# Loading of the constant tables and per-layer parameter vectors, rescheduled around the first layer's input projection

A Trainium2 kernel in Tile, reviewed for correctness before it was run.

## The reference

~~~python
import jax, jax.numpy as jnp
from jax import lax
import numpy as np
D_MODEL = 1024
BATCH = 1
SEQ = 512
DEPTH = 2
GRID_W = 64
CTX_LEN = 256
N_HEADS = 8
QK_NOPE = 64
QK_ROPE = 32
V_DIM = 64
Q_LORA = 256
KV_LORA = 128
ROPE_BASE = 10000.0
Q_BLOCK = 128
SGU_DIM = 256
SGU_HEADS = 4
CHUNK = 128
POOL_DIM = 256
POOL_WINDOWS = (2, 4, 8, 16)
N_POOL = len(POOL_WINDOWS)
POOL_GDIM = POOL_DIM // N_POOL
FOURIER_DIM = 256
FOURIER_HEADS = 4
ATTN_DIM = N_HEADS * V_DIM
MIX_DIM = ATTN_DIM + SGU_DIM + POOL_DIM + FOURIER_DIM
OFF_Q = 0
OFF_KV = OFF_Q + Q_LORA
OFF_KR = OFF_KV + KV_LORA
OFF_SGU = OFF_KR + QK_ROPE
OFF_POOL = OFF_SGU + 2 * SGU_DIM
OFF_FOURIER = OFF_POOL + POOL_DIM
IN_DIM = OFF_FOURIER + FOURIER_DIM
D_FF = ((8 * D_MODEL + 3 * 256 - 1) // (3 * 256)) * 256
LN_EPS = 1e-6
DEEPNORM_ALPHA = (2.0 * DEPTH) ** 0.25
DEEPNORM_BETA = (8.0 * DEPTH) ** -0.25
kernel_name = 'hybrid_parallel_mixer_dit'
def layer_norm(x, g, b):
    xf = x.astype(jnp.float32)
    mu = jnp.mean(xf, axis=-1, keepdims=True)
    var = jnp.mean(jnp.square(xf - mu), axis=-1, keepdims=True)
    return ((xf - mu) * lax.rsqrt(var + LN_EPS)).astype(x.dtype) * g + b
def rms_norm(x, g):
    xf = x.astype(jnp.float32)
    return (xf * lax.rsqrt(jnp.mean(jnp.square(xf), axis=-1, keepdims=True) + LN_EPS)).astype(x.dtype) * g
def axial_rope_angles(length):
    rows = length // GRID_W
    row = jnp.repeat(jnp.arange(rows), GRID_W).astype(jnp.float32)
    col = jnp.tile(jnp.arange(GRID_W), rows).astype(jnp.float32)
    n_freq = QK_ROPE // 4
    inv_freq = ROPE_BASE ** (-jnp.arange(n_freq, dtype=jnp.float32) / n_freq)
    return row[:, None] * inv_freq, col[:, None] * inv_freq
def rotate(x, ang):
    k = x.shape[-1] // 2
    x1, x2 = x[..., :k], x[..., k:]
    cos = jnp.cos(ang)[None, :, None, :].astype(x.dtype)
    sin = jnp.sin(ang)[None, :, None, :].astype(x.dtype)
    return jnp.concatenate([x1 * cos - x2 * sin, x1 * sin + x2 * cos], axis=-1)
def axial_rope(x, angles):
    ang_r, ang_c = angles
    half = x.shape[-1] // 2
    return jnp.concatenate([rotate(x[..., :half], ang_r), rotate(x[..., half:], ang_c)], axis=-1)
def mla_qkv(proj, q_norm, w_uq, kv_norm, w_uk, w_uv, angles):
    B, L, _ = proj.shape
    cq = rms_norm(proj[..., OFF_Q:OFF_KV], q_norm)
    ckv = rms_norm(proj[..., OFF_KV:OFF_KR], kv_norm)
    k_rope = proj[..., OFF_KR:OFF_SGU][:, :, None, :]
    q = (cq @ w_uq).reshape(B, L, N_HEADS, QK_NOPE + QK_ROPE)
    k_nope = (ckv @ w_uk).reshape(B, L, N_HEADS, QK_NOPE)
    v = (ckv @ w_uv).reshape(B, L, N_HEADS, V_DIM)
    q_nope, q_rope = q[..., :QK_NOPE], q[..., QK_NOPE:]
    if angles is not None:
        q_rope = axial_rope(q_rope, angles)
        k_rope = axial_rope(k_rope, angles)
    q = jnp.concatenate([q_nope, q_rope], axis=-1)
    k = jnp.concatenate([k_nope, jnp.broadcast_to(k_rope, (B, L, N_HEADS, QK_ROPE))], axis=-1)
    return q, k, v
def attend(q, k, v):
    s = jnp.einsum('bqhd,bkhd->bhqk', q, k).astype(jnp.float32) * (QK_NOPE + QK_ROPE) ** -0.5
    p = jax.nn.softmax(s, axis=-1).astype(v.dtype)
    return jnp.einsum('bhqk,bkhd->bqhd', p, v)
def blocked_attend(q, k, v):
    B, L, H, d = q.shape
    nb = L // Q_BLOCK
    qb = q.reshape(B, nb, Q_BLOCK, H, d).transpose(1, 0, 2, 3, 4)
    ob = lax.map(lambda qi: attend(qi, k, v), qb)
    return ob.transpose(1, 0, 2, 3, 4).reshape(B, L, H * V_DIM)
def spatial_gating(uv, g, b, w_s, b_s):
    B, L, _ = uv.shape
    u, v = uv[..., :SGU_DIM], uv[..., SGU_DIM:]
    v = layer_norm(v, g, b).reshape(B, L // CHUNK, CHUNK, SGU_HEADS, SGU_DIM // SGU_HEADS)
    mixed = jnp.einsum('gpq,bnqgc->bnpgc', w_s, v) + b_s.T[:, :, None]
    return u * mixed.reshape(B, L, SGU_DIM)
def multiscale_pool(p, w_pool, pool_scale):
    B, L, _ = p.shape
    cs = jnp.concatenate([jnp.zeros((B, 1, POOL_DIM), jnp.float32),
                          jnp.cumsum(p.astype(jnp.float32), axis=1)], axis=1)
    t = jnp.arange(L)
    outs = []
    for gi, w in enumerate(POOL_WINDOWS):
        lo = jnp.clip(t - w // 2, 0, L)
        hi = jnp.clip(t + w // 2, 0, L)
        seg = cs[:, :, gi * POOL_GDIM:(gi + 1) * POOL_GDIM]
        mean = (seg[:, hi] - seg[:, lo]) / (hi - lo).astype(jnp.float32)[None, :, None]
        tok = p[..., gi * POOL_GDIM:(gi + 1) * POOL_GDIM]
        outs.append((mean.astype(p.dtype) - tok) @ w_pool[gi])
    return jnp.concatenate(outs, axis=-1) * pool_scale
def fourier_mix(f, w_f):
    B, L, _ = f.shape
    fh = f.astype(jnp.float32).reshape(B, L, FOURIER_HEADS, FOURIER_DIM // FOURIER_HEADS)
    spec = jnp.fft.fft2(fh, axes=(1, 3), norm='ortho').real
    return spec.astype(f.dtype).reshape(B, L, FOURIER_DIM) @ w_f
def local_mixers(proj, sgu_g, sgu_b, w_s, b_s, w_pool, pool_scale, w_f):
    return jnp.concatenate([
        spatial_gating(proj[..., OFF_SGU:OFF_POOL], sgu_g, sgu_b, w_s, b_s),
        multiscale_pool(proj[..., OFF_POOL:OFF_FOURIER], w_pool, pool_scale),
        fourier_mix(proj[..., OFF_FOURIER:IN_DIM], w_f),
    ], axis=-1)
def residual_tail(x, mix, g1, sh2, sc2, g2, w_out, ln1g, ln1b, w1, w3, w2, ln2g, ln2b):
    x = layer_norm(DEEPNORM_ALPHA * x + g1 * (mix @ w_out), ln1g, ln1b)
    h = x * (1.0 + sc2) + sh2
    ffn = (jax.nn.silu(h @ w1) * (h @ w3)) @ w2
    return layer_norm(DEEPNORM_ALPHA * x + g2 * ffn, ln2g, ln2b)
def setup_inputs(seed: int = 0) -> dict:
    key = jax.random.key(seed)
    ks = jax.random.split(key, 32)
    f32 = jnp.float32
    def nrm(k, shape, scale):
        return jax.random.normal(k, shape, f32) * scale
    def gain(k, shape):
        return 1.0 + 0.02 * jax.random.normal(k, shape, f32)
    beta = DEEPNORM_BETA
    return {
        'x': nrm(ks[0], (BATCH, SEQ, D_MODEL), 1.0),
        'c': nrm(ks[1], (BATCH, D_MODEL), 1.0),
        'ctx': nrm(ks[2], (BATCH, CTX_LEN, D_MODEL), 1.0),
        'c_ctx': nrm(ks[3], (D_MODEL,), 1.0),
        'w_mod': nrm(ks[4], (DEPTH, D_MODEL, 6 * D_MODEL), 0.5 * D_MODEL ** -0.5),
        'b_mod': nrm(ks[5], (DEPTH, 6 * D_MODEL), 0.02),
        'w_in': nrm(ks[6], (DEPTH, D_MODEL, IN_DIM), D_MODEL ** -0.5),
        'q_norm': gain(ks[7], (DEPTH, Q_LORA)),
        'w_uq': nrm(ks[8], (DEPTH, Q_LORA, N_HEADS * (QK_NOPE + QK_ROPE)), Q_LORA ** -0.5),
        'kv_norm': gain(ks[9], (DEPTH, KV_LORA)),
        'w_uk': nrm(ks[10], (DEPTH, KV_LORA, N_HEADS * QK_NOPE), KV_LORA ** -0.5),
        'w_uv': nrm(ks[11], (DEPTH, KV_LORA, N_HEADS * V_DIM), KV_LORA ** -0.5),
        'sgu_ln_g': gain(ks[12], (DEPTH, SGU_DIM)),
        'sgu_ln_b': nrm(ks[13], (DEPTH, SGU_DIM), 0.02),
        'w_spatial': nrm(ks[14], (DEPTH, SGU_HEADS, CHUNK, CHUNK), CHUNK ** -0.5),
        'b_spatial': gain(ks[15], (DEPTH, SGU_HEADS, CHUNK)),
        'w_pool': nrm(ks[16], (DEPTH, N_POOL, POOL_GDIM, POOL_GDIM), POOL_GDIM ** -0.5),
        'pool_scale': gain(ks[17], (DEPTH, POOL_DIM)),
        'w_fourier': nrm(ks[18], (DEPTH, FOURIER_DIM, FOURIER_DIM), FOURIER_DIM ** -0.5),
        'w_out': nrm(ks[19], (DEPTH, MIX_DIM, D_MODEL), beta * MIX_DIM ** -0.5),
        'ln1_g': gain(ks[20], (DEPTH, D_MODEL)),
        'ln1_b': nrm(ks[21], (DEPTH, D_MODEL), 0.02),
        'w_ffn1': nrm(ks[22], (DEPTH, D_MODEL, D_FF), D_MODEL ** -0.5),
        'w_ffn3': nrm(ks[23], (DEPTH, D_MODEL, D_FF), D_MODEL ** -0.5),
        'w_ffn2': nrm(ks[24], (DEPTH, D_FF, D_MODEL), beta * D_FF ** -0.5),
        'ln2_g': gain(ks[25], (DEPTH, D_MODEL)),
        'ln2_b': nrm(ks[26], (DEPTH, D_MODEL), 0.02),
    }
def reference(x, c, ctx, c_ctx, w_mod, b_mod, w_in, q_norm, w_uq, kv_norm, w_uk, w_uv,
              sgu_ln_g, sgu_ln_b, w_spatial, b_spatial, w_pool, pool_scale, w_fourier,
              w_out, ln1_g, ln1_b, w_ffn1, w_ffn3, w_ffn2, ln2_g, ln2_b):
    B, L, _ = x.shape
    angles = axial_rope_angles(L)
    silu_c = jax.nn.silu(c)
    silu_cc = jax.nn.silu(c_ctx)
    x_ctx = ctx
    for l in range(DEPTH):
        last = l == DEPTH - 1
        mod = silu_c @ w_mod[l] + b_mod[l]
        sh1, sc1, g1, sh2, sc2, g2 = [m[:, None, :] for m in jnp.split(mod, 6, axis=-1)]
        mod_c = silu_cc @ w_mod[l] + b_mod[l]
        sh1c, sc1c, g1c, sh2c, sc2c, g2c = jnp.split(mod_c, 6, axis=-1)
        h = x * (1.0 + sc1) + sh1
        h_c = x_ctx * (1.0 + sc1c) + sh1c
        proj = h @ w_in[l]
        proj_c = h_c @ w_in[l]
        q, k, v = mla_qkv(proj, q_norm[l], w_uq[l], kv_norm[l], w_uk[l], w_uv[l], angles)
        q_c, k_c, v_c = mla_qkv(proj_c, q_norm[l], w_uq[l], kv_norm[l], w_uk[l], w_uv[l], None)
        attn = blocked_attend(q, jnp.concatenate([k_c, k], axis=1), jnp.concatenate([v_c, v], axis=1))
        mix = jnp.concatenate([attn, local_mixers(proj, sgu_ln_g[l], sgu_ln_b[l], w_spatial[l], b_spatial[l],
                                                  w_pool[l], pool_scale[l], w_fourier[l])], axis=-1)
        x_new = residual_tail(x, mix, g1, sh2, sc2, g2, w_out[l], ln1_g[l], ln1_b[l],
                              w_ffn1[l], w_ffn3[l], w_ffn2[l], ln2_g[l], ln2_b[l])
        if not last:
            attn_c = attend(q_c, k_c, v_c).reshape(B, x_ctx.shape[1], ATTN_DIM)
            mix_c = jnp.concatenate([attn_c, local_mixers(proj_c, sgu_ln_g[l], sgu_ln_b[l], w_spatial[l],
                                                          b_spatial[l], w_pool[l], pool_scale[l],
                                                          w_fourier[l])], axis=-1)
            x_ctx = residual_tail(x_ctx, mix_c, g1c, sh2c, sc2c, g2c, w_out[l], ln1_g[l], ln1_b[l],
                                  w_ffn1[l], w_ffn3[l], w_ffn2[l], ln2_g[l], ln2_b[l])
        x = x_new
    return x
_drawn_inputs = setup_inputs
def setup_inputs(seed=0):
    import zlib
    import numpy as np
    out = dict(_drawn_inputs(seed))
    spreads = {}
    factors = {'ctx': 8.0,
     'c_ctx': 6.686,
     'b_mod': 4.551,
     'q_norm': 8.0,
     'w_uq': 6.334,
     'kv_norm': 8.0,
     'w_uk': 6.819,
     'sgu_ln_g': 8.0,
     'sgu_ln_b': 8.0,
     'b_spatial': 8.0,
     'pool_scale': 8.0}
    for name, (base, spread) in spreads.items():
        noise = np.random.default_rng([zlib.crc32(name.encode()), seed]).standard_normal(out[name].shape)
        drawn = base * np.exp(spread * noise) if base else spread * noise
        out[name] = __import__('jax').numpy.asarray(drawn.astype(out[name].dtype))
    for name, factor in factors.items():
        out[name] = (out[name] * factor).astype(out[name].dtype)
    return out
~~~

## The kernel before

This version read memory that it had not written, or went out of bounds:

~~~text
RuntimeError: Attempt to read data for sbuf tensor rk_92 (id: 9) accessed memory that's uninitialized
~~~

Parts that the change does not touch are left out, as marked.

~~~python
import math
from contextlib import ExitStack
import numpy as np
import concourse.bass as bass
import concourse.tile as tile
from concourse import mybir
from concourse.masks import make_identity
from concourse._compat import with_exitstack
F32 = mybir.dt.float32
F32R = mybir.dt.float32r
AF = mybir.ActivationFunctionType
ALU = mybir.AluOpType
AX = mybir.AxisListType.X
MARK = lambda label: None
P = 128
D = 1024
KD = D // P
LX, LC = 512, 256
NTX, NTC = LX // P, LC // P
NT = NTX + NTC
LJ = LX + LC
NH = 8
DFF = 2816
NF = DFF // P
ALPHA = 4.0 ** 0.25
EPS = 1e-6
QSCALE = 96.0 ** -0.5
POOLW = (2, 4, 8, 16)
OA, OB, OD, OC = 0, 416, 928, 1184
NA, NB_, ND, NC_ = 416, 512, 256, 256
NAT = 448
UW = 1032
KO = (4, 5, 6, 7, 8, 9, 0, 1, 2, 3)
WW = 1032
PC, PX, PL = 8, 280, 800
FX, FC = LX // 2 + 2, LC // 2 + 2
def host_tables():
# ... lines 38 to 43 left out
    sgn = np.tile(np.repeat([-1.0, 1.0], 8), 2)
    cos, sin = np.cos(ang), np.sin(ang) * sgn
    rq = np.ones((P, LX))
    rq[64:96] = cos.T
    rq[96:128] = sin.T
    rk = np.stack([cos, sin], 0).reshape(2, NTX, P, 32).transpose(2, 0, 1, 3)
    d = np.arange(64)
    a64 = 2 * np.pi * ((d[:, None] * d[None]) % 64) / 64
    cb, sb = np.zeros((P, P)), np.zeros((P, P))
    for h in range(2):
        cb[h * 64:h * 64 + 64, h * 64:h * 64 + 64] = np.cos(a64)
        sb[h * 64:h * 64 + 64, h * 64:h * 64 + 64] = -np.sin(a64)
    def dft(L):
        n = L // 2 + 2
        tt = np.arange(L)[:, None]
        k = np.arange(n)[None]
        a = 2 * np.pi * ((tt * k) % L) / L
        c, s = np.cos(a), np.sin(a)
        s[(2 * tt * k) % L == 0] = 0.0
        c[:, L // 2 + 1:] = 0.0
        s[:, L // 2:] = 0.0
        return np.stack([c, s], 1) / math.sqrt(L * 64.0)
    cnt = np.zeros((P, 2, 5, 8))
    e = np.arange(8)
    for gi, w in enumerate(POOLW):
        r = slice((gi % 2) * 64, (gi % 2) * 64 + 64)
        lo = np.minimum(e + w // 2, LC) - np.maximum(e - w // 2, 0)
        tl = LC - 8 + e
        hi = np.minimum(tl + w // 2, LC) - np.maximum(tl - w // 2, 0)
        cnt[r, gi // 2, 0] = 1.0 / lo
        cnt[r, gi // 2, 1] = 1.0 / lo
        cnt[r, gi // 2, 2] = 1.0 / hi
        cnt[r, gi // 2, 3] = 1.0 / hi
        cnt[r, gi // 2, 4] = 1.0 / w
    f4 = lambda a: np.ascontiguousarray(a, dtype=np.float32)
    return dict(t_rq=f4(rq), t_rk=f4(rk), t_cb=f4(np.stack([cb, sb], 1)),
                t_fx=f4(dft(LX)), t_fc=f4(dft(LC)), t_cnt=f4(cnt))
@with_exitstack
def hybrid_kernel(ctx: ExitStack, tc: tile.TileContext, out: bass.AP, g: dict):
    nc = tc.nc
    cp = ctx.enter_context(tc.tile_pool(name="cp", bufs=1))
    stp = ctx.enter_context(tc.tile_pool(name="stp", bufs=8))
    yp = ctx.enter_context(tc.tile_pool(name="yp", bufs=5))
    sp = ctx.enter_context(tc.tile_pool(name="sp", bufs=4))
    wp = ctx.enter_context(tc.tile_pool(name="wp", bufs=5))
    up = ctx.enter_context(tc.tile_pool(name="up", bufs=22))
    rvp = ctx.enter_context(tc.tile_pool(name="rvp", bufs=3))
    ps2 = ctx.enter_context(tc.tile_pool(name="ps2", bufs=2, space=bass.MemoryType.PSUM))
    ps1 = ctx.enter_context(tc.tile_pool(name="ps1", bufs=4, space=bass.MemoryType.PSUM))
    drp = ctx.enter_context(tc.tile_pool(name="drp", bufs=1, space=bass.MemoryType.DRAM))
    cnt = [0]
    def nm(s):
        cnt[0] += 1
        return f"{s}_{cnt[0]}"
    def U(dt=F32, n=UW):
        return up.tile([P, UW], dt, tag="U", name=nm("u"))[:, :n]
    def Y(n=512):
        return yp.tile([P, 512], F32, tag="Y", name=nm("y"))[:, :n]
    def ST(n):
        return stp.tile([P, 16], F32, tag="st", name=nm("st"))[:, :n]
    def BC():
        return U(n=D)
    def S4(n=UW):
        return sp.tile([P, UW], F32, tag="S4", name=nm("s4"))[:, :n]
    def W8():
        return wp.tile([P, 2, WW], F32R, tag="W8", name=nm("w8"))
    def PS():
        return ps1.tile([P, 512], F32, tag="S", name=nm("ps"))
    def PD():
        return ps2.tile([P, 2, 512], F32, tag="D", name=nm("pd"))
    scoped = [None]
    kT, ckvT = [], []
    def phase(kind):
        if scoped[0] is not None:
            scoped[0].__exit__(None, None, None)
            scoped[0] = None
        if kind is None:
            return
        scoped[0] = tc.tile_pool(name=nm(kind), bufs={"inp": 10, "att": 1, "ffn": 10}[kind], reuse_waits="tile")
        sc[0] = scoped[0].__enter__()
        if kind == "att":
            kT[:] = [sc[0].tile([P, 2, LJ], F32R, name=nm("kT")) for _ in range(3)]
            ckvT[:] = [sc[0].tile([P, 2, LJ], F32R, name=nm("ckvT"))]
    sc = [None]
    def I(dt=F32, n=UW):
        return sc[0].tile([P, UW], dt, tag="I", name=nm("i"))[:, :n]
    def FT():
        return sc[0].tile([P, UW], F32, tag="F", name=nm("f"))[:, :D]
    def E():
        return sc[0].tile([P, LJ], F32, tag="E", name=nm("e"), bufs=6)
    f = lambda ap: ap.bitcast(F32)
    A_ = nc.scalar
    V_ = nc.vector
    G_ = nc.gpsimd
    T_ = nc.tensor
    def split(hi, lo, src, hi_eng="a"):
        if hi_eng == "a":
            A_.copy(out=hi, in_=src)
        else:
            V_.tensor_copy(hi, src)
        V_.tensor_tensor(out=lo, in0=src, in1=f(hi), op=ALU.subtract)
    def mm3(ps, lh, ll, rh, rl, start, stop):
        T_.matmul(ps, lhsT=ll, rhs=rh, start=start, stop=False)
        T_.matmul(ps, lhsT=lh, rhs=rl, start=False, stop=False)
        T_.matmul(ps, lhsT=lh, rhs=rh, start=False, stop=stop)
    def wload(src, shape, scale=None):
        n = int(np.prod(shape))
        st = S4(n)
        w = W8()
        dims = " ".join(f"d{i}" for i in range(len(shape)))
        kw = {f"d{i}": s for i, s in enumerate(shape)}
        v = lambda ap: ap.rearrange(f"p ({dims}) -> p {dims}", **kw) if len(shape) > 1 else ap
        nc.sync.dma_start(out=v(st), in_=src)
        if scale is not None:
            V_.tensor_scalar(out=st, in0=st, scalar1=scale, scalar2=None, op0=ALU.mult)
        split(w[:, 0, :n], w[:, 1, :n], st)
        return v(w[:, 0, :n]), v(w[:, 1, :n])
    ident = cp.tile([P, P], F32, name="ident")
    make_identity(nc, ident)
    mhalf = cp.tile([P, 8], F32, name="mhalf")
    V_.memset(mhalf, -0.5)
    rq = cp.tile([P, LX], F32, name="rq")
    rk = cp.tile([P, 2, NTX, 32], F32, name="rk")
    cb = cp.tile([P, 2, P], F32, name="cb")
    ic = cp.tile([P, 2, 5, 8], F32, name="ic")
    modT = cp.tile([P, 2, 4, 2, KD], F32, name="modT")
    PV = cp.tile([P, 2, 41], F32, name="PV")
    sst = cp.tile([P, KD, 32], F32, name="sst")
    gd = drp.tile([2, 2, 2, D], F32, name="gd")
    xn = drp.tile([LX, D], F32, name="xn")
    xc = drp.tile([LC, D], F32, name="xc")
    bte = [cp.tile([P, 256], F32, name=f"bte{i}") for i in range(2)]
    cr = Y(P)
    nc.sync.dma_start(out=cr[0:8], in_=g["c"].rearrange("o (k p) -> (o k) p", p=P))
    nc.sync.dma_start(out=cr[8:16], in_=g["c_ctx"].rearrange("(k p) -> k p", p=P))
    pc = PS()
    T_.transpose(pc[:, :16], cr[:16], ident[:16, :16])
    V_.memset(sst, 0.0)
    A_.activation(out=sst[:, :, 0:2], in_=pc[:, :16].rearrange("p (s k) -> p k s", s=2), func=AF.Silu)
    def params(l):
        pr = Y(P)
        r = 0
        for n, k in (("q_norm", 2), ("kv_norm", 1), ("ln1_g", 8), ("ln1_b", 8), ("ln2_g", 8), ("ln2_b", 8),
                     ("pool_scale", 2)):
            nc.sync.dma_start(out=pr[r:r + k], in_=g[n][l:l + 1, :].rearrange("o (k p) -> (o k) p", p=P))
            r += k
        nc.sync.dma_start(out=pr[r:r + 4], in_=g["b_spatial"][l])
        p = PS()
        T_.transpose(p[:, :41], pr[:41], ident[:41, :41])
        V_.tensor_copy(PV[:, l], p[:, :41])
    pv = lambda l, o, k: PV[:, l, o + k:o + k + 1]
    PQ, PKV, PG1, PB1, PG2, PB2, PPS, PBS = 0, 2, 3, 11, 19, 27, 35, 37
    def mods(l, types, c0, n, early=False):
        bt = bte.pop() if early else Y(n)
        G_.memset(bt, 0.0)
        for i, ty in enumerate(types):
            for s in range(2):
                nc.sync.dma_start(out=bt[64 * i + s:64 * i + s + 33:32, :],
                                    in_=g["b_mod"][l, ty * D + c0:ty * D + c0 + 2 * n].rearrange("(j n) -> j n", n=n))
        src = g["w_mod"][l].rearrange("(k p) (t c) -> k p t c", p=P, t=6)
        we = []
        if early:
            for k in range(KD):
                w = U(n=4 * n)
                nc.sync.dma_start(out=w.rearrange("p (t c) -> p t c", t=2),
                                  in_=src[k, :, types[0]:types[0] + 2, c0:c0 + 2 * n])
                we.append([w[:, :2 * n], w[:, 2 * n:]])
            yield
        ps = PS()
        for k in range(KD):
            if early:
                ws = we[k]
            else:
                ws = []
                for ty in types:
                    w = S4(2 * n)
                    nc.sync.dma_start(out=w, in_=src[k, :, ty, c0:c0 + 2 * n])
                    ws.append(w)
            for j in range(4):
                T_.matmul(ps[32 * j:32 * j + 32, :n], lhsT=sst[:, k, :], rhs=ws[j // 2][:, (j % 2) * n:(j % 2 + 1) * n],
                          start=(k == 0), stop=(k == KD - 1), tile_position=(0, 32 * j))
            yield
        m = Y(n)
        V_.tensor_tensor(out=m, in0=ps[:, :n], in1=bt, op=ALU.add)
        pt = None
        ni = n // P
        for i, ty in enumerate(types):
            if ty in (2, 5):
                for s in range(2):
                    nc.sync.dma_start(out=gd[l, ty // 5, s].rearrange("(j n) -> j n", n=n),
                                        in_=m[64 * i + s:64 * i + s + 33:32, :])
                continue
            slot = {0: 0, 1: 1, 3: 2, 4: 3}[ty]
            if pt is None:
                pt = PS()
                for q in range(ni):
                    T_.transpose(pt[:, q * P:(q + 1) * P], m[:, q * P:(q + 1) * P], ident)
            pv_ = pt[:, :n].rearrange("p (i j r) -> p i j r", i=ni, j=4)
            for s in range(2):
                dst = modT[:, l, slot, s, c0 // P:c0 // P + 2 * ni].rearrange("p (j i) -> p i j", i=ni)
                if slot in (1, 3):
                    V_.tensor_scalar(out=dst, in0=pv_[:, :, 2 * i:2 * i + 2, s], scalar1=1.0, scalar2=None, op0=ALU.add)
                else:
                    V_.tensor_copy(dst, pv_[:, :, 2 * i:2 * i + 2, s])
    def run(gen):
        for _ in gen:
            pass
    filler = []
    def fill(n=1):
        while n and filler:
            try:
                next(filler[0])
                n -= 1
            except StopIteration:
                filler.pop(0)
    plan, ready, pos = [], {}, [0]
    def ahead(n):
        while pos[0] < min(n, len(plan)):
            key, thunk = plan[pos[0]]
            ready[key] = thunk()
            pos[0] += 1
    def getw(key, la=2):
        i = index[key]
        ahead(i + 1 + la)
        return ready.pop(key)
    index = {}
    def add(key, src, shape):
        index[key] = len(plan)
        plan.append((key, lambda: wload(src, shape)))
    def fold(l, slot, s, pg, pb):
        ab = cp.tile([P, 2, KD], F32, name=nm("ab"))
        V_.tensor_tensor(out=ab[:, 0], in0=pg, in1=modT[:, l, slot + 1, s], op=ALU.mult)
        V_.tensor_tensor(out=ab[:, 1], in0=pb, in1=modT[:, l, slot + 1, s], op=ALU.mult)
        V_.tensor_tensor(out=ab[:, 1], in0=ab[:, 1], in1=modT[:, l, slot, s], op=ALU.add)
        return ab[:, 0], ab[:, 1]
    def to_hT(tiles, dst, Acol, Bcol, ks=range(KD)):
        n = len(tiles) * P
        for k in ks:
            ps = PS()
            for i, t in enumerate(tiles):
                T_.transpose(ps[:, i * P:(i + 1) * P], t[:, k * P:(k + 1) * P], ident)
            y = Y(n)
            A_.activation(out=y, in_=ps[:, :n], func=AF.Identity, scale=Acol[:, k:k + 1], bias=Bcol[:, k:k + 1])
            d = dst(k)
            split(d[:, 0], d[:, 1], y)
    def rstd(var, n, scale, out_):
        G_.tensor_scalar(out=out_, in0=var, scalar1=scale, scalar2=EPS, op0=ALU.mult, op1=ALU.add)
        G_.tensor_tensor(out=out_, in0=out_, in1=mhalf[:, :n], op=ALU.pow)
    def ln_stats(src, w):
        st = stp.tile([P, 2, 6], F32, tag="bn", name=nm("bn"))
        nch = (w + 511) // 512
        for i in range(nch):
            V_.bn_stats(out=st[:, i], in_=src[:, i * 512:min(w, (i + 1) * 512)])
        mv = ST(3)
        V_.bn_aggr(out=mv[:, 0:2], in_=st[:, :nch].rearrange("p a b -> p (a b)"))
        rstd(mv[:, 1:2], 1, 1.0, mv[:, 2:3])
        return mv
    def gates(l, which, s, src=None):
        t = (src or BC)()
        nc.sync.dma_start(out=t, in_=gd[l, which, s:s + 1, :].to_broadcast([P, D]))
        return t
    def lnbc(name, l, scale=None, src=None):
        t = (src or BC)()
        nc.sync.dma_start(out=t, in_=g[name][l:l + 1, :].to_broadcast([P, D]))
        if scale is not None:
            A_.mul(t, t, scale)
        return t
    class Stream:
        def __init__(self, s, l):
            self.s = s
            self.nt = NTX if s == 0 else NTC
            self.L = self.nt * P
            self.jt = NTC if s == 0 else 0
            self.off = self.jt * P
        def alloc(self, n, src=None):
            r = []
            if self.s == 0:
                for _ in range(n):
                    r.append((src or U)(F32R, 1024).rearrange("p (a b) -> p a b", a=2))
            else:
                for i in range(0, n, 2):
                    t = (src or U)(F32R, 1024).rearrange("p (k a b) -> p k a b", k=2, a=2)
                    r += [t[:, j] for j in range(min(2, n - i))]
            return r
    def inproj(l, groups, make_h):
# ... lines 329 to 333 left out
        for gi, grp in enumerate(groups):
            c0 = 0 if (l == 0 or grp[0][0].s == 0) else 256
            acc = []
            for i in range(0, len(grp), 2):
                if i < 4 and (l == 0 or grp[0][0].s == 0):
                    d = PD()
                    acc += [d[:, 0], d[:, 1]]
                else:
                    acc += [PS(), PS()]
            for k in range(KD):
                if k % 2 == 0:
                    w = getw(("A", l, gi, k), 1)
                make_h(k, grp)
                if l == 0 and k < 4:
                    fill(2)
                for (st, t), a in zip(grp, acc):
# ... lines 350 to 361 left out
            ahead(index[("A", l, gi, 6)] + 3)
            if l == 0 and gi == 0:
                filler[:0] = later
            for st, t in grp:
# ... lines 366 to 387 left out
        for tp in range(2):
            krp = [at[(0, 2 * tp)][:, 384:416], at[(0, 2 * tp + 1)][:, 384:416]]
            for i, kr in enumerate(krp):
                tt = 2 * tp + i
                tmp = Y(64)
                v = lambda ap: ap.rearrange("p (h c i) -> p h c i", h=2, c=2)
                sv = v(rk[:, 1, tt])
                tv = v(tmp[:, 0:32])
                kv_ = v(kr)
                G_.tensor_tensor(out=tv[:, :, 0], in0=kv_[:, :, 1], in1=sv[:, :, 0], op=ALU.mult)
                G_.tensor_tensor(out=tv[:, :, 1], in0=kv_[:, :, 0], in1=sv[:, :, 1], op=ALU.mult)
                G_.tensor_tensor(out=tmp[:, 32:64], in0=kr, in1=rk[:, 0, tt], op=ALU.mult)
                G_.tensor_tensor(out=kr, in0=tmp[:, 0:32], in1=tmp[:, 32:64], op=ALU.add)
        for a in at.values():
            G_.tensor_copy(a[:, NA:NAT], a[:, 384:NA])
        return at
    def chunk_b(l, streams):
# ... lines 405 to 419 left out
        sgb = Y().rearrange("p (a c) -> p a c", a=2)
        nc.sync.dma_start(out=sgb[:, 0], in_=g["sgu_ln_g"][l:l + 1, :].to_broadcast([P, 256]))
        nc.sync.dma_start(out=sgb[:, 1], in_=g["sgu_ln_b"][l:l + 1, :].to_broadcast([P, 256]))
        for st in streams:
            n = st.nt * 256
# ... lines 425 to 481 left out
    def qkv_prep(l, streams, at):
# ... lines 483 to 502 left out
        st4 = S4(D)
        nc.sync.dma_start(out=st4[:, 0:512], in_=g["w_uk"][l])
        nc.sync.dma_start(out=st4[:, 512:], in_=g["w_uv"][l])
        V_.tensor_scalar(out=st4, in0=st4, scalar1=pv(l, PKV, 0), scalar2=None, op0=ALU.mult)
        wkv = W8()
# ... lines 508 to 517 left out
        for k in range(2):
            st4 = S4(768)
            nc.sync.dma_start(out=st4, in_=g["w_uq"][l][k * P:(k + 1) * P, :])
            sc = ST(1)
            G_.tensor_scalar(out=sc, in0=pv(l, PQ, k), scalar1=QSCALE, scalar2=None, op0=ALU.mult)
# ... lines 523 to 549 left out
    def make_q(st, h, wq):
# ... lines 551 to 554 left out
        if st.s == 0:
            y = Y()
            V_.tensor_tensor(out=y, in0=ps, in1=rq, op=ALU.mult)
            split(q[:, 0], q[:, 1], y)
        else:
# ... lines 560 to 596 left out
    def weigh(st, h, qp, es, vt, av):
        nk = NT if st.s == 0 else NTC
        for kp in range(nk // 2):
# ... lines 600 to 607 left out
            for k2 in range(2):
                k = 2 * kp + k2
                for a in (1, 0):
                    T_.matmul(av[:, qp * 256:(qp + 1) * 256], lhsT=vt[k][:, h, :],
                              rhs=pT[:, a, k2 * 256:(k2 + 1) * 256],
                              start=(k == 0 and a == 1), stop=(k == nk - 1 and a == 0))
    def attention(st, vt, wkv, wq):
        nq = st.nt // 2
# ... lines 616 to 650 left out
        for i, (h, qp) in enumerate(steps):
            if h % 2 == 0 and qp == 0:
                rv[h // 2] = rvp.tile([P, NTX, 2], F32, tag="rv", name=nm("rv"))
            es[(h, qp)] = scores(st, h, qp, q[h], rv[h // 2])
            if qp == 0 and h % 2 and h < NH - 1:
                make_k(h // 2 + 1, wkv, st)
            if qp == 0 and h < NH - 1:
                q[h + 1] = make_q(st, h + 1, wq)
            if i >= lag:
                tail(*steps[i - lag])
            yield
        for i in range(len(steps) - lag, len(steps)):
            tail(*steps[i])
    def spatial(l, streams):
        ws4 = S4(512)
        nc.sync.dma_start(out=ws4.rearrange("p (g q) -> p g q", g=4), in_=g["w_spatial"][l].rearrange("g p q -> p g q"))
        ps = PS()
        for i in range(4):
# ... lines 669 to 686 left out
    def pool_sums(l, streams, pts):
# ... lines 688 to 691 left out
        for m in range(2):
# ... lines 693 to 706 left out
            d = a
            V_.scalar_tensor_tensor(out=d[:, rng], in0=b[:, rng], scalar=ic[:, m, 4, 0:1], in1=p[:, rng],
                                    op0=ALU.mult, op1=ALU.subtract)
            for st in streams:
                for ct in (0, 2):
                    o = (PX if st.s == 0 else PC) + (0 if ct == 0 else st.L - 8)
                    e8 = slice(o, o + 8)
                    G_.tensor_tensor(out=d[:, e8], in0=b[:, e8], in1=ic[:, m, ct], op=ALU.mult)
                    G_.tensor_tensor(out=d[:, e8], in0=d[:, e8], in1=p[:, e8], op=ALU.subtract)
            for st in streams:
# ... lines 717 to 721 left out
    def pool_proj(l, streams, dds):
        wst = Y(256)
        G_.memset(wst, 0.0)
        for gi in range(4):
            r = 64 * (gi % 2)
            nc.sync.dma_start(out=wst[r:r + 64, (gi // 2) * P + r:(gi // 2) * P + r + 64], in_=g["w_pool"][l, gi])
        wb = W8()
        split(wb[:, 0, :256], wb[:, 1, :256], wst)
# ... lines 730 to 738 left out
    def fourier(l, streams):
        wf = S4(512)
        nc.sync.dma_start(out=wf.rearrange("p (k n) -> p k n", k=2), in_=g["w_fourier"][l].rearrange("(k p) n -> p k n", p=P))
        gw = W8()
        G = [[None, None], [None, None]]
        for cs in range(2):
            ps = PS()
            for k in range(2):
                T_.matmul(ps[:, k * 256:(k + 1) * 256], lhsT=cb[:, cs], rhs=wf[:, k * 256:(k + 1) * 256],
                          start=True, stop=True)
            split(gw[:, 0, cs * 512:(cs + 1) * 512], gw[:, 1, cs * 512:(cs + 1) * 512], ps)
        for st in streams:
            F = FX if st.s == 0 else FC
# ... lines 752 to 755 left out
            Z = []
# ... lines 757 to 767 left out
            for m in range(2):
# ... lines 769 to 777 left out
                H = st.L // 2
# ... lines 779 to 785 left out
    def ln1(l, st, t, r):
        rows = slice(t * P, (t + 1) * P)
        for hf in range(2):
            hs = slice(hf * 512, (hf + 1) * 512)
            xr = Y()
            if l == 0:
                nc.sync.dma_start(out=xr, in_=g["x" if st.s == 0 else "ctx"][0, rows, hs])
                V_.scalar_tensor_tensor(out=r[:, hs], in0=xr, scalar=ALPHA, in1=r[:, hs], op0=ALU.mult, op1=ALU.add)
            else:
                nc.sync.dma_start(out=xr, in_=xn[rows, hs])
                V_.tensor_tensor(out=r[:, hs], in0=r[:, hs], in1=xr, op=ALU.add)
        mv = ln_stats(r, D)
# ... lines 798 to 818 left out
    def wout_ctx(l, st):
# ... lines 820 to 822 left out
        for i in range(2):
            r = U(n=D)
            V_.tensor_tensor(out=r, in0=acc[i], in1=gbc, op=ALU.mult)
            rs.append(r)
        yield
        for i in range(2):
            n = ln1(l, st, i, rs[i])
            nc.sync.dma_start(out=xc[i * P:(i + 1) * P], in_=n)
            yield
    def ffn_chunks(l):
        r, i = [], 0
# ... lines 834 to 837 left out
    def wout_ffn(l, streams, final):
        chunks = ffn_chunks(l)
        X = streams[0]
# ... lines 841 to 858 left out
        if len(streams) > 1:
            C = streams[1]
            ns = []
            for i in range(C.nt):
                n = FT()
                nc.sync.dma_start(out=n, in_=xc[i * P:(i + 1) * P])
                ns.append(n)
            C.hT = C.alloc(KD)
            to_hT(ns, lambda k: C.hT[k], *fold2(l, C))
        to_hT(n0, lambda k: X.hT[k][:, :, 0:256], a, b)
        for i in range(2):
            yacc[(0, i)] = residual(n0[i], bc)
        acc = wout_mm(l, X, 1)
        n1 = [res_ln1(l, X, 2 + i, acc[i], gbc, FT) for i in range(2)]
        ch = chunks[0]
        MARK(f"ffn{l}a")
        parts = [(X, slice(0, 256))]
        if len(streams) > 1:
            parts.insert(0, (C, slice(0, 256)))
        aT = {st.s: st.alloc(len(ch)) for st in streams}
        w13 = []
        for fi, ft in enumerate(ch):
            w13.append((getw(("1", l, ft), 1), getw(("3", l, ft), 1)))
        for st, sl in parts:
            for fi, ft in enumerate(ch):
                upk(st, sl, *w13[fi], aT[st.s][fi])
        to_hT(n1, lambda k: X.hT[k][:, :, 256:512], a, b)
        for fi, ft in enumerate(ch):
            upk(X, slice(256, 512), *w13[fi], aT[0][fi])
        for i in range(2):
            yacc[(0, 2 + i)] = residual(n1[i], bc)
        if len(streams) > 1:
            for i in range(2):
                yacc[(1, i)] = residual(ns[i], bc)
        MARK(f"ffn{l}")
        gb = {st.s: gates(l, 1, st.s, FT) for st in streams}
        res = {}
        for ci, ch in enumerate(chunks):
            last = ci == len(chunks) - 1
            if last:
                MARK(f"ffn{l}z")
            if ci:
                aT = {st.s: st.alloc(len(ch)) for st in streams}
                for fi, ft in enumerate(ch):
                    w1, w3 = getw(("1", l, ft)), getw(("3", l, ft))
                    for st in streams:
                        upk(st, slice(0, st.L), w1, w3, aT[st.s][fi])
                    fill(2)
            w2 = [getw(("2", l, ft)) for ft in ch]
            if last:
                bc = (lnbc("ln2_g", l), lnbc("ln2_b", l)) if final else \
                    (lnbc("ln2_g", l, ALPHA), lnbc("ln2_b", l, ALPHA))
            for st in streams:
                for t in range(st.nt):
                    ts_ = slice(t * P, (t + 1) * P)
                    pd = PD()
                    ya = yacc[(st.s, t)]
                    tt = FT()
                    bn = stp.tile([P, 2, 6], F32, tag="bn", name=nm("bn")) if last else None
                    for hf in range(2):
                        hs = slice(hf * 512, (hf + 1) * 512)
                        for fi in range(len(ch)):
                            d = aT[st.s][fi]
                            mm3(pd[:, hf], d[:, 0, ts_], d[:, 1, ts_], w2[fi][0][:, hs], w2[fi][1][:, hs], fi == 0,
                                fi == len(ch) - 1)
                        if last:
                            V_.tensor_tensor(out=tt[:, hs], in0=pd[:, hf], in1=gb[st.s][:, hs], op=ALU.mult)
                            V_.tensor_tensor(out=ya[:, hs], in0=ya[:, hs], in1=tt[:, hs], op=ALU.add)
                            V_.bn_stats(out=bn[:, hf], in_=ya[:, hs])
                    if not last:
                        V_.tensor_tensor(out=tt, in0=pd.rearrange("p a b -> p (a b)"), in1=gb[st.s], op=ALU.mult)
                        G_.tensor_tensor(out=ya, in0=ya, in1=tt, op=ALU.add)
                        continue
                    mv = ST(4)
                    V_.bn_aggr(out=mv[:, 0:2], in_=bn.rearrange("p a b -> p (a b)"))
                    rstd(mv[:, 1:2], 1, 1.0, mv[:, 2:3])
                    rows = slice(t * P, (t + 1) * P)
                    V_.scalar_tensor_tensor(out=mv[:, 3:4], in0=mv[:, 0:1], scalar=-1.0, in1=mv[:, 2:3],
                                            op0=ALU.mult, op1=ALU.mult)
                    if not final:
                        A_.activation(out=ya, in_=ya, func=AF.Identity, scale=mv[:, 2:3], bias=mv[:, 3:4])
                        if st.s == 0:
                            q = FT()
                            G_.tensor_tensor(out=q, in0=ya, in1=bc[0], op=ALU.mult)
                            G_.tensor_tensor(out=q, in0=q, in1=bc[1], op=ALU.add)
                            nc.sync.dma_start(out=xn[rows], in_=q)
                        res[(st.s, t)] = ya
                        continue
                    for hf in range(2):
                        hs = slice(hf * 512, (hf + 1) * 512)
                        A_.activation(out=ya[:, hs], in_=ya[:, hs], func=AF.Identity, scale=mv[:, 2:3],
                                      bias=mv[:, 3:4])
                        G_.tensor_tensor(out=ya[:, hs], in0=ya[:, hs], in1=bc[0][:, hs], op=ALU.mult)
                        e = V_ if t == st.nt - 1 else G_
                        e.tensor_tensor(out=ya[:, hs], in0=ya[:, hs], in1=bc[1][:, hs], op=ALU.add)
                        nc.sync.dma_start(out=out[0, rows, hs], in_=ya[:, hs])
        return res
    X, C = Stream(0, 0), Stream(1, 0)
    allg = [(X, t) for t in range(NTX)] + [(C, t) for t in range(NTC)]
    agroups = [[allg], [allg[0:2], allg[2:4], allg[4:6]]]
    for l in range(2):
        wi = g["w_in"][l]
        rows = lambda k, n, c, m: wi[k * P:(k + n) * P, c:c + m].rearrange("(a p) n -> p a n", p=P)
        for gi, grp in enumerate(agroups[l]):
            c0 = 0 if (l == 0 or grp[0][0].s == 0) else 256
            for k in range(0, KD, 2):
                add(("A", l, gi, k), rows(k, 2, OA + c0, NA - c0), (2, NA - c0))
        for k in range(0, KD, 2):
            add(("B", l, k), rows(k, 2, OB, NB_), (2, NB_))
        for c, o in (("D", OD), ("C", OC)):
            for k in range(0, KD, 4):
                add((c, l, k), rows(k, 4, o, 256), (4, 256))
        for st in ([C, X] if l == 0 else [X]):
            for gp in range(st.nt // 2):
                for k in KO:
                    add(("O", l, st.s, gp, k), g["w_out"][l][k * P:(k + 1) * P, :], (D,))
        for ch in ffn_chunks(l):
            for ft in ch:
                fs = slice(ft * P, (ft + 1) * P)
                for n in ("1", "3"):
                    add((n, l, ft), g["w_ffn" + n][l][:, fs].rearrange("(k p) f -> p k f", p=P), (KD, P))
            for ft in ch:
                add(("2", l, ft), g["w_ffn2"][l][ft * P:(ft + 1) * P, :], (D,))
    MARK("mods0")
    phase("inp")
    toks = {(st.s, t): I(n=D) for st, t in allg}
    def xload(hf, grp):
        for st, t in grp:
            nc.sync.dma_start(out=toks[(st.s, t)][:, hf * 512:(hf + 1) * 512],
                              in_=g["x" if st.s == 0 else "ctx"][0, t * P:(t + 1) * P, hf * 512:(hf + 1) * 512])
    xload(0, allg[:4])
    ma = mods(0, (0, 1), 0, 256, early=True)
    next(ma)
    ahead(2)
    mb = mods(0, (0, 1), 512, 256, early=True)
    xload(0, allg[4:])
    next(mb)
    xload(1, allg)
    run(ma)
    filler.append(mb)
    later = [mods(0, (2, 3), 0, 512), mods(0, (4, 5), 0, 512)]
    for l in range(2):
        last = l == 1
        streams = [X, C]
        for st in streams:
            st.hT = []
        def make_h(k, grp):
            if l == 0 and k == 4:
                fill(1)
            for st in streams:
                ts_ = [t for s_, t in grp if s_ is st]
                if not ts_:
                    continue
                if len(st.hT) <= k:
                    st.hT += st.alloc(1 if st.s == 0 else 2)
                sl = slice(ts_[0] * P, (ts_[-1] + 1) * P)
                to_hT([toks[(st.s, t)] for t in ts_], lambda kk: st.hT[kk][:, :, sl], *AB[st.s], ks=[k])
        if l == 0:
            AB = {st.s: (modT[:, 0, 1, st.s], modT[:, 0, 0, st.s]) for st in streams}
        else:
            AB = {st.s: fold(1, 0, st.s, PV[:, 0, PG2:PG2 + 8], PV[:, 0, PB2:PB2 + 8]) for st in streams}
        act = streams if l == 0 else [X]
        for st in act:
            st.mix = [None] * 10
        MARK(f"A{l}")
        at = inproj(l, agroups[l], make_h)
        if l == 0:
            params(0)
            params(1)
            for t, n in ((rq, "t_rq"), (rk, "t_rk"), (cb, "t_cb"), (ic, "t_cnt")):
                nc.sync.dma_start(out=t, in_=g[n])
        if l == 1:
            phase("inp")
        MARK(f"B{l}")
        chunk_b(l, act)
        MARK(f"D{l}")
        pts = chunk_d(l, act)
        MARK(f"pool{l}")
        dds = pool_sums(l, act, pts)
        MARK(f"sgu{l}")
        for st in act:
            st.mix[4:6] = st.alloc(2)
        spatial(l, act)
        MARK(f"C{l}")
        chunk_c(l, act)
        MARK(f"poolp{l}")
        for st in act:
            st.mix[6:8] = st.alloc(2)
        pool_proj(l, act, dds)
        MARK(f"four{l}")
        for st in act:
            st.mix[8:10] = st.alloc(2)
        fourier(l, act)
        fill(99)
        phase("att")
        MARK(f"qkv{l}")
        vt, wkv, wq = qkv_prep(l, streams, at)
        if l == 0:
            MARK("att0.1")
            run(attention(C, vt, wkv, wq))
            MARK("att0.0p")
        ax = attention(X, vt, wkv, wq)
        next(ax)
        next(ax)
        if l == 0:
            MARK("wo0.1")
            wc = wout_ctx(l, C)
            next(wc)
            MARK("att0.0")
            next(ax)
            next(wc)
            next(ax)
            run(wc)
        MARK(f"att{l}.0")
        run(ax)
        phase("ffn")
        if l == 0:
            filler += [mods(1, (0, 1), 0, 512), mods(1, (2, 3), 0, 512), mods(1, (4, 5), 0, 512)]
        toks = wout_ffn(l, act, last)
    phase(None)
_INS = ['x', 'c', 'ctx', 'c_ctx', 'w_mod', 'b_mod', 'w_in', 'q_norm', 'w_uq', 'kv_norm', 'w_uk', 'w_uv',
        'sgu_ln_g', 'sgu_ln_b', 'w_spatial', 'b_spatial', 'w_pool', 'pool_scale', 'w_fourier', 'w_out',
        'ln1_g', 'ln1_b', 'w_ffn1', 'w_ffn3', 'w_ffn2', 'ln2_g', 'ln2_b']
def kernel(**inputs):
    import concourse.bacc as _bacc
    from concourse.bass_utils import run_bass_kernel_spmd as _run
    nc = _bacc.Bacc("TRN2", target_bir_lowering=False, num_devices=1)
    arrays, args = {}, {}
    tabs = host_tables()
    for name in _INS + list(tabs):
        a = np.ascontiguousarray(tabs[name] if name in tabs else inputs[name])
        arrays[f"in_{name}_dram"] = a
        args[name] = nc.dram_tensor(f"in_{name}_dram", a.shape, mybir.dt.from_np(a.dtype), kind="ExternalInput").ap()
    out = nc.dram_tensor("out_0_dram", (1, LX, D), F32, kind="ExternalOutput").ap()
    with tile.TileContext(nc, schedule_with_timeline_sim=True) as tc:
        hybrid_kernel(tc, out, args)
    r = _run(nc, [arrays], core_ids=[0])
    return r.results[0]["out_0_dram"]
~~~

## The change

The rotary, Fourier and pooling tables and the per-layer parameter rows are fetched during the first layer's input projection, at k-tile 6, so the start of the kernel keeps its DMA time for tokens, modulation weights and `w_in`. `params` becomes a generator: its first step issues the row loads into a staging tile. Its second step, run after the projection, transposes the rows and copies them to `PV`. The tables are therefore requested before the key rotation at the end of `inproj` needs them.

~~~diff
--- before.py
+++ after.py
@@ -187,8 +187,9 @@
                      ("pool_scale", 2)):
             nc.sync.dma_start(out=pr[r:r + k], in_=g[n][l:l + 1, :].rearrange("o (k p) -> (o k) p", p=P))
             r += k
         nc.sync.dma_start(out=pr[r:r + 4], in_=g["b_spatial"][l])
+        yield
         p = PS()
         T_.transpose(p[:, :41], pr[:41], ident[:41, :41])
         V_.tensor_copy(PV[:, l], p[:, :41])
     pv = lambda l, o, k: PV[:, l, o + k:o + k + 1]
@@ -996,16 +997,22 @@
     xload(1, allg)
     run(ma)
     filler.append(mb)
     later = [mods(0, (2, 3), 0, 512), mods(0, (4, 5), 0, 512)]
+    pars = [params(0), params(1)]
     for l in range(2):
         last = l == 1
         streams = [X, C]
         for st in streams:
             st.hT = []
         def make_h(k, grp):
             if l == 0 and k == 4:
                 fill(1)
+            if l == 0 and k == 6:
+                for t, n in ((rq, "t_rq"), (rk, "t_rk"), (cb, "t_cb"), (ic, "t_cnt")):
+                    nc.sync.dma_start(out=t, in_=g[n])
+                for p in pars:
+                    next(p)
             for st in streams:
                 ts_ = [t for s_, t in grp if s_ is st]
                 if not ts_:
                     continue
@@ -1022,12 +1029,10 @@
             st.mix = [None] * 10
         MARK(f"A{l}")
         at = inproj(l, agroups[l], make_h)
         if l == 0:
-            params(0)
-            params(1)
-            for t, n in ((rq, "t_rq"), (rk, "t_rk"), (cb, "t_cb"), (ic, "t_cnt")):
-                nc.sync.dma_start(out=t, in_=g[n])
+            for p in pars:
+                run(p)
         if l == 1:
             phase("inp")
         MARK(f"B{l}")
         chunk_b(l, act)
~~~

## The check

The check is the build for the chip, then a run in the instruction-level simulator with its race detector on. The run must end, and the outputs must be finite and agree with the reference within bounds. The ways it can end:

A. it passes
B. a data race: two accesses to the same memory (SBUF, PSUM or DRAM) that nothing orders, a PSUM bank conflict among them
C. a semaphore race: a wait that different increments can meet, or an increment or clear that is not ordered with a wait and can change what the wait sees
D. deadlock or hang: instructions wait on each other for ever, whether the build finds the cycle, the simulator stops, or the run times out
E. NaN or inf turns up in an output or on the way
F. wrong values: finite, but they differ from the reference by more than the check allows
G. a read of memory that was never written or still holds another tile's data, or an access out of bounds
H. the build refuses the kernel: no space, an operand or instruction that the hardware rules do not allow, or a check of the builder such as low-precision accumulation
I. the chip stops the program with an error

## The review, before the run

**Earlier fault.** `inproj` ends with the key rotation, which reads `rk[:, 1, tt]` and `rk[:, 0, tt]` on GpSimd. The old code issued the `t_rk` load after `inproj` returned, so no write preceded the read. The load now sits in `make_h` under `if l == 0 and k == 6`. `inproj` calls `make_h(k, grp)` inside `for k in range(KD)`, and the rotation follows that loop. The write therefore precedes the read in program order, and Tile supplies the DMA-to-GpSimd wait. The host table is (128, 2, 4, 32), the same shape as the `rk` tile, so every element is written.

**Trip count.** `agroups[0] = [allg]` is a single group, so `make_h(6, ...)` runs exactly once with `l == 0`. Each generator gets one `next`, stops at its only `yield`, and `run(p)` finishes it. Layer 1 has three groups, but the `l == 0` test excludes them. Neither `next` can raise StopIteration.

**Names.** `t`, `n` and `p` in the new block are locals of `make_h`. The comprehensions below bind their own `t`. `pars` is defined before the layer loop. `params` has no other visible caller.

**Other tables and `PV`.** `rq` is read in `make_q`, `cb` in `fourier`, and `ic` in `pool_sums`, all after `inproj`. `PV` is still written after `inproj`, exactly where it was before, and its visible readers come later: `qkv_prep`, and `fold` for layer 1.

**Staging rows.** The row counts are 2+1+8+8+8+8+2 = 37, plus four from `b_spatial`, which makes 41. The transpose reads `pr[:41]` over 128 columns, and all of it is written.

**Y slots, the place that deserves least trust.** `yp` has five slots under one tag. The two `pr` tiles now stay live from k=6 until the transposes after the projection, which leaves three.
- In `make_h` for k=6 and k=7, `to_hT` needs one `y` at a time.
- `mb` is already finished. Its first `next` was explicit, `fill(2)` at k=0..3 makes eight more, and `fill(1)` at k=4 runs its tail. It also takes its bias tile from `bte`, not from Y.
- After the k loop, `filler[:0] = later` makes the 512-wide `mods` generators available. Such a generator keeps `bt` across its yields and adds `m` at the end. The filler advances only its head generator, so the two do not overlap.
- No visible `fill` runs before the `params` transposes, so the worst count is `pr`, `pr` and one scratch tile, which is three.
- The rotation uses one `tmp` at a time and contains no `fill`.

First writes of a tag follow code order, so a live count of at most five leaves the oldest unscheduled write a slot. A deadlock would need the omitted evacuation lines to hold more than three Y tiles at once beside the two `pr` tiles. The six `at` entries are halves of three U tiles, so they take no Y slot.

**PSUM.** The accumulators take two D tiles and two S tiles in layer 0. The transpose destinations in `params` are allocated where they were before, after the projection, so bank pressure does not change. No partial `mods` accumulator holds an S slot there, which leaves room.

**Races.** The tables live in the `cp` pool with one writer each. Each `pr` is written by DMA and read by one transpose. Slot reuse and semaphores are Tile's, and the change adds no manual synchronisation or aliasing.

**Sync queue.** Parameter loads may wait for Y slots behind ScalarE and VectorE readers of older `y` tiles. Those readers do not depend on DMAs issued later, so no cycle forms.

**Numerics and space.** No arithmetic changed, and no pool grew. The previous build reached the simulator, so space and operand rules held. The rotation signs check out: the table carries -sin for the first eight of each half and +sin for the second, as the reference requires.

The remaining risk lies in code past the old stopping point, which the previous run never reached, and in the omitted lines.

Chances: A 0.81, B 0.02, C 0.01, D 0.05, E 0.01, F 0.04, G 0.04, H 0.02, I 0.00.

Forecast: A

## The result

The version passed the check.

## Why

**The earlier run locates the old fault.** It stopped on `sbuf tensor rk_92 ... accessed memory that's uninitialized`. In that version the `t_rk` load stood after `at = inproj(l, agroups[l], make_h)`. The rotation at the end of `inproj` already reads `in1=sv[:, :, 0]`, with `sv = v(rk[:, 1, tt])`, and `in1=rk[:, 0, tt]`. Those reads preceded the only write in code order, so there was no earlier write for Tile to order them behind.

**The new place puts the write first.** The loads now stand in `make_h` under `if l == 0 and k == 6:`. `inproj` calls `make_h(k, grp)` inside `for k in range(KD):`, and the rotation follows that loop. Tile tracks the tile `rk` and makes GpSimd wait for the DMA. `host_tables` builds `rk` as (128, 2, 4, 32), the shape of the tile, so no byte is left unwritten. `rq`, `cb` and `ic` travel in the same loop, and their visible readers come after `inproj`.

**The trip count is one.** `agroups[0]` is `[allg]`, a single group, so k=6 occurs once with `l == 0`. Each generator gets one `next(p)`, stops at its only `yield`, and is finished by `run(p)`. Without the `l == 0` test, the three groups of layer 1 would call `next` on spent generators, and StopIteration would end the build (not run).

**`PV` is still written.** Once `params` holds a `yield`, the old bare calls `params(0)` and `params(1)` would only create generators and issue nothing. `for p in pars: run(p)` replaces them. Had they stayed alone, `PV` would never be filled (not run). The row loads fill 2+1+8+8+8+8+2+4 = 41 rows, exactly what `pr[:41]` reads.

**The Y pool holds.** `yp` has `bufs=5`. Both `pr` tiles are written at k=6 and released by the transposes after `inproj`, which leaves three slots meanwhile.
- `mb` stops at nine yields: one after its weight loads and one for each of eight k-tiles. One explicit `next` and eight from `fill(2)` at k=0..3 use them up, and `fill(1)` at k=4 runs its tail. It is finished before k=6, as far as the visible calls show.
- After the loop the visible worst case is two `pr` and one scratch tile, which is three.

The visible scratch users wait on work already issued and not on the `params` transposes, so their slots come free. The pass confirms that no slot cycle exists.

**PSUM demand is unchanged.** The `yield` stands before `p = PS()`, so that tile is still requested after the projection.

**What the evidence does not settle.** Some lines of `inproj` are left out, so the exact peak of Y slots is not counted in full. No run shows how much error margin remained, nor whether k=6 is faster than an earlier k. The old simulation stopped at `rk`, so it says nothing about the values or accesses of what had not yet run; of the two, only the new run does.

## On a chip

The simulator pass does not show the order in which DMAs actually land on a chip. The Trainium skill's page on DMA bandwidth and descriptors says that only the full completion count means all the data has arrived, so the table loads rest on Tile's waits for that count. No run on a chip is shown.

## The review in hindsight

The forecast was right. The deciding step was the first one: the review tied the old error to the rotation inside `inproj`, then showed that `make_h(6, ...)` comes before it. Counting `agroups[0] = [allg]` as one group closed the question of a repeated `next`.

It also put its doubt in a sensible place. Holding two `pr` tiles across the rest of the projection is the slot cost of the change, and the review counted the live tiles against the five slots. Its nine-yield count for `mb` agrees with the code.

One real flaw is that its accounting after the k loop is presented as a worst count, although part of the evacuation code is left out. It does name that gap as the condition for a deadlock, so the conclusion was not overstated. Its description of `to_hT` needing one `y` at a time skips that `make_h` calls it once for each of two streams, which makes two tiles per k. They are used one after the other, so the count stands.

## What to carry to other kernels

When a load is moved to fix a read of unwritten memory, find the first reader in code order, including readers inside helper functions, and check that the new place is reached before it on exactly the intended trips. When a function becomes a generator, check every call site: a bare call then issues nothing, and each `next` that is not guarded against StopIteration must match a `yield`. A tile that now lives across a yield keeps its slot, so recount the live tiles of its tag against that tag's `bufs`.
